# A change to a kernel

A Trainium2 kernel in raw Bass. Each change is traced through the code before it is run; then its result is given, and at the end why.

## The inputs

From the reference program:

~~~python
D_MODEL = 2048
BATCH = 1
SEQ = 256
DEPTH = 2
N_MIXERS = 2
FOX_HEADS = 16
FOX_HEAD_DIM = D_MODEL // FOX_HEADS
RET_HEADS = 8
RET_QK_DIM = D_MODEL // RET_HEADS
RET_V_DIM = 2 * RET_QK_DIM
D_FF = 4 * D_MODEL
Q_BLOCK = 128
RET_CHUNK = 128
RMS_EPS = 1e-6
ROPE_BASE = 10000.0
N_FOX = (DEPTH + 1) // 2
N_RET = DEPTH // 2
kernel_name = "fox_retnet_hybrid_trunk"
_drawn_inputs = setup_inputs
def setup_inputs(seed: int = 0) -> dict:
    key = jax.random.key(seed)
    ks = jax.random.split(key, 24)
    D = D_MODEL
    def w(k, shape, fan_in):
        return jax.random.normal(k, shape, jnp.float32) * (fan_in ** -0.5)
    def gain(k, shape):
        return 1.0 + 0.05 * jax.random.normal(k, shape, jnp.float32)
    fd = FOX_HEADS * FOX_HEAD_DIM
    rk = RET_HEADS * RET_QK_DIM
    rv = RET_HEADS * RET_V_DIM
    return {
        "x": jax.random.normal(ks[0], (BATCH, SEQ, D), jnp.float32),
        "fox_norm": gain(ks[1], (N_FOX, D)),
        "fox_wq": w(ks[2], (N_FOX, D, fd), D),
        "fox_wk": w(ks[3], (N_FOX, D, fd), D),
        "fox_wv": w(ks[4], (N_FOX, D, fd), D),
        "fox_wf": w(ks[5], (N_FOX, D, FOX_HEADS), D),
        "fox_bf": jax.random.uniform(ks[6], (N_FOX, FOX_HEADS), jnp.float32, 1.0, 5.0),
        "fox_wo": w(ks[7], (N_FOX, fd, D), fd),
        "ret_norm": gain(ks[8], (N_RET, D)),
        "ret_wq": w(ks[9], (N_RET, D, rk), D),
        "ret_wk": w(ks[10], (N_RET, D, rk), D),
        "ret_wv": w(ks[11], (N_RET, D, rv), D),
        "ret_wg": w(ks[12], (N_RET, D, rv), D),
        "ret_gn": gain(ks[13], (N_RET, rv)),
        "ret_wo": w(ks[14], (N_RET, rv, D), rv),
        "mlp_norm": gain(ks[15], (DEPTH, D)),
        "mlp_up": w(ks[16], (DEPTH, D, D_FF), D),
        "mlp_down": w(ks[17], (DEPTH, D_FF, D), D_FF),
        "final_norm": gain(ks[18], (D,)),
    }
def setup_inputs(seed=0):
    import zlib
    import numpy as np
    out = dict(_drawn_inputs(seed))
    spreads = {}
    factors = {'ret_gn': 3.155}
    for name, (base, spread) in spreads.items():
        noise = np.random.default_rng([zlib.crc32(name.encode()), seed]).standard_normal(out[name].shape)
        drawn = base * np.exp(spread * noise) if base else spread * noise
        out[name] = __import__('jax').numpy.asarray(drawn.astype(out[name].dtype))
    for name, factor in factors.items():
        out[name] = (out[name] * factor).astype(out[name].dtype)
    return out
~~~

## The kernel

This version passes the check below. Parts that the changes do not touch are left out, as marked.

~~~python
from collections import namedtuple
from contextlib import ExitStack
import concourse.bass as bass
from concourse import mybir
from concourse.alu_op_type import AluOpType as ALU
F32 = mybir.dt.float32
F32R = mybir.dt.float32r
ACT = mybir.ActivationFunctionType
AX_X = mybir.AxisListType.X
P = 128
D = 2048
S = 256
TOKS = S // P
NB = 512
# ... lines 15 to 23 left out
RET_HEADS, RET_QK, RET_V = 8, 256, 512
RET_HALF = RET_HEADS // 2
# ... lines 26 to 153 left out
def list_staged():
    staged, of_turn = QUADS, []
    ups = SUPER * QUADS
    for quads, turns in ((ups, ups), (QUADS, OF_FOUR), (RET_HEADS, 0), (QUADS, OF_FOUR), (ups, ups)):
# ... lines 158 to 180 left out
        before, start = dict(self.base), dict(self.off)
# ... lines 182 to 190 left out
def build_trunk(nc, x, x_t, w_stream, gains, gn, wf, bf, consts, decay, out):
    with ExitStack() as ctx:
# ... lines 193 to 204 left out
        gain = sb("gain", D)
# ... lines 206 to 255 left out
        gate_r = [cut(2048 + t * NB, NB) for t in range(TOKS)]
# ... lines 257 to 259 left out
        gn_t = cut(3840, RET_V)
# ... lines 261 to 304 left out
        gain_in = sem("gain_in")
# ... lines 306 to 322 left out
        table_in = sem("table_in")
# ... lines 324 to 328 left out
        silu_made = pair("silu_made")
# ... lines 330 to 332 left out
        gated = pair("gated")
# ... lines 334 to 342 left out
        t1_out, p7_out = sem("t1_out"), sem("p7_out")
        u_made, v_made, g_made = sem("u_made"), sem("v_made"), sem("g_made")
# ... lines 345 to 349 left out
        qk_park = nc.dram_tensor("qk_park", (RET_HEADS, P, TOKS * NB), F32, kind="Internal").ap()
# ... lines 351 to 396 left out
            load_x(0)
            load_slot(6)
            load_slot(7)
            load_x(1)
            sp.dma_start(wf_raw, wf).then_inc(wf_in, 16)
            for s in range(SLOTS):
                sp.wait_ge(lo_made, SLOTS + s - RAW + 1)
                sp.dma_start(raw[:, s % RAW * SW:(s % RAW + 1) * SW], w_stream[1, s]).then_inc(raw_in[s % RAW], 16)
                if s == 0:
                    sp.dma_start(bias_f, bf).then_inc(bias_in, 16)
                if s == 1:
                    sp.dma_start(const[:, 0:P], consts[:, 0:P]).then_inc(ident_in, 16)
            sp.dma_start(const[:, P:C_END], consts[:, P:C_END]).then_inc(const_in, 16)
            def load_blocks(first, last, before):
                with sp.Fori(first, last) as b:
                    for s in range(SLOTS):
                        sp.wait_ge(lo_made, b * SLOTS + (s - RAW + 1 - before * SLOTS))
                        sp.dma_start(raw[:, s % RAW * SW:(s % RAW + 1) * SW],
                                     w_stream[bass.ds(b, 1), s].rearrange("o p n -> (o p) n")
                                     ).then_inc(raw_in[s % RAW], 16)
            def load_units():
                for u, unit in enumerate(UNITS):
                    for load in range(LOADS_OF[unit.kind]):
                        r, _, taken_from = PLACES[u, load]
                        if u == PAIRS + RET_UNITS and load < RAW_MLP - RAW:
                            sp.wait_ge(mlp_lo, tile_count(wo_unit(1, 1), B11))
                        elif taken_from:
                            sp.wait_ge(mlp_lo, tile_count(taken_from[0], last_tile_of_load(*taken_from)))
                        elif r < RAW:
                            sp.wait_ge(lo_made, FOX_BLOCKS * SLOTS - RAW + r + 1)
                        b, s = block_and_slot(u, load)
                        sp.dma_start(mlp_raw(u, load), w_stream[unit.block + b, s]).then_inc(mlp_raw_in[r], 16)
            load_blocks(2, FOX_BLOCKS, 0)
            load_units()
            sp.wait_ge(scaled_dve, 1)
            sp.dma_start(out[0:P, :], y[:, 0:D]).then_inc(stored, 16)
            for n in range(QUADS - 1):
                sp.wait_ge(scaled_dve, 2 + n)
                c = slice(n * NB, (n + 1) * NB)
                sp.dma_start(out[P:2 * P, c], y[:, D + n * NB:D + (n + 1) * NB]).then_inc(stored, 16)
            sp.wait_ge(stored, 16 * (1 + QUADS))
        @block.gpsimd
        def _(pool):
            pool.memset(wf_split[:, WF_COLS:].bitcast(F32), 0.0).then_inc(zeros_set, 1)
            pool.memset(log_f_group[:, :], 0.0).then_inc(zeros_set, 1)
            fox_staged = QUADS
            mlp_staged = SUPER * QUADS + QUADS
            ret_staged = RET_HEADS + QUADS
            last_use = [0, fox_staged, fox_staged + mlp_staged, fox_staged + mlp_staged + ret_staged]
            def load_gain(n):
                for t in range(TOKS):
                    wait(pool, staged[t], last_use[n])
                pool.dma_start(gain[:, :], gains[n]).then_inc(gain_in, 16)
            pool.wait_ge(lo_made, SLOTS)
            load_gain(0)
            load_gain(1)
            def turn(n):
                pool.wait_ge(turned, n + 1)
                pool.dma_start(park[n], stage_both[:, :]).then_inc(parked, 16)
                pool.wait_ge(parked, 16 * (n + 1))
                wait(pool, turn_out, n)
                rows = park[n].rearrange("(a c) (b k) -> b c a k", a=GRID, b=GRID)
                for g in range(GRID):
                    pool.dma_start(evac_both[g * TB:(g + 1) * TB, :].rearrange("p (a k) -> p a k", a=GRID),
                                   rows[g]).then_inc(fetched, 16)
            for n in range(MLP_NORM_AT):
                turn(n)
            pool.wait_ge(mlp_lo, MLP_TILES)
            def turn_qk(hd):
                pool.wait_ge(qk_turned, hd + 1)
                pool.dma_start(qk_park[hd], evac_both[:, :]).then_inc(qk_parked, 16)
                pool.wait_ge(qk_parked, 16 * (hd + 1))
                wait(pool, score_done, FOX_HEADS + hd)
                rows = qk_park[hd].rearrange("(a c) (b k) -> b c a k", a=GRID, b=GRID)
                for g in range(GRID):
                    pool.dma_start(qkT[g * TB:(g + 1) * TB, :].rearrange("p (a k) -> p a k", a=GRID),
                                   rows[g]).then_inc(qk_fetched, 16)
            def head(hd):
                wait(pool, inner_made, hd)
                wait(pool, gated[1], hd)
# ... lines 477 to 488 stand in the diff
            for n in range(UPS_AT[1], TURNS):
                turn(n)
            load_gain(3)
        @block.tensor
        def _(pe):
            T = Tally("block", "tr0", "tr1", "staged0", "staged1", "group", "ret_head")
            def product(lhs, tok, first, last, fresh=False, banks=acc):
                hi_t, lo_t = lhs
                for s in range(first, last):
                    if s == 0:
                        wait(pe, acc_out[tok], T("block"))
                        if fresh:
                            pe.wait_ge(tr_out[tok], T(f"tr{tok}"))
                    if tok == 0:
                        pe.wait_ge(lo_made, T("block") * SLOTS + (s + 1))
                    for kk in range(PER_SLOT):
                        kt = s * PER_SLOT + kk
                        x_cols = slice(tok * D + kt * P, tok * D + (kt + 1) * P)
                        w_cols = slot_cols(s, kk)
                        pe.matmul(banks[tok][:, :], hi_t[:, x_cols], w_hi[:, w_cols], start=(kt == 0), stop=False)
                        pe.matmul(banks[tok][:, :], hi_t[:, x_cols], w_lo[:, w_cols], start=False, stop=False)
                        m = pe.matmul(banks[tok][:, :], lo_t[:, x_cols], w_hi[:, w_cols], start=False,
                                      stop=(kt == KT - 1))
                    if s == SLOTS - 1:
                        m.then_inc(acc_done[tok], 1)
                    elif tok == TOKS - 1:
                        m.then_inc(w_used, 1)
            def batch(tok, by_act=False, blocks_ago=0):
                if by_act:
                    pe.wait_ge(acc_out[tok], T("block", 1 - blocks_ago))
                else:
                    T.up(f"staged{tok}")
                    pe.wait_ge(staged[tok], T(f"staged{tok}"))
                wait(pe, tr_out[tok], T(f"tr{tok}"))
                for j in range(NB // P):
                    m = pe.transpose(tr[tok][:, j * P:(j + 1) * P], stage[tok][:, j * P:(j + 1) * P], ident)
                m.then_inc(tr_done[tok], 1)
                T.up(f"tr{tok}")
            def run_block(lhs, mid0=None, mid1=None, fresh=False, banks=acc):
                product(lhs, 0, 0, 5, fresh, banks)
                if mid0:
                    mid0()
                product(lhs, 0, 5, 8, banks=banks)
                product(lhs, 1, 0, 4, fresh, banks)
                if mid1:
                    mid1()
                product(lhs, 1, 4, 8, banks=banks)
                T.up("block")
            xT, aT = (xT_hi, xT_lo), (aT_hi, aT_lo)
            pending = lambda: batch(1)
            own = lambda: batch(0)
            pe.wait_ge(warm_set, 1)
            for _ in range(WARM):
                pe.matmul(tr[0][:, 0:S], stage[0][:, 0:P], stage[0][:, 0:S], start=True, stop=True)
            def both_of_slot(banks, s):
                for kk in range(PER_SLOT):
                    kt = s * PER_SLOT + kk
                    if T("block") == 0:
                        pe.wait_ge(xT_made, kt + 1)
                    if T("block") == 0 and s == 0 and kk == 0:
                        pe.wait_ge(half_made, 1)
                    elif kk == 0 or s == 0:
                        pe.wait_ge(lo_made, T("block") * SLOTS + (s + 1))
                    w_cols = slot_cols(s, kk)
                    for tok in range(TOKS):
                        x_cols = slice(tok * D + kt * P, tok * D + (kt + 1) * P)
                        bank = banks[tok]
                        pe.matmul(bank[:, :], xT_hi[:, x_cols], w_hi[:, w_cols], start=(kt == 0), stop=False)
                        pe.matmul(bank[:, :], xT_hi[:, x_cols], w_lo[:, w_cols], start=False, stop=False)
                        m = pe.matmul(bank[:, :], xT_lo[:, x_cols], w_hi[:, w_cols], start=False,
                                      stop=(kt == KT - 1))
                        if kt == KT - 1:
                            m.then_inc(acc_done[tok], 1)
                if s < SLOTS - 1:
                    m.then_inc(w_used, 1)
            def forget_gate():
                pe.wait_ge(wf_made, 1)
                pe.wait_ge(zeros_set, 2)
                z = sc[1][:, 0:S]
                for kt in range(KT):
# ... lines 569 to 796 left out
            def mlp_pair(m, i):
# ... lines 798 to 806 left out
                seven_pair(mlp_unit(m, i), xT if i % 4 < 2 else aT, between, turned=was_normed,
                           heads_done=RET_HEADS * m, end=m == 1 and i == PAIRS - 1, first_turn=first_turn, turns=turns)
# ... lines 809 to 872 left out
        def _(act):
# ... lines 874 to 1118 left out
            def squares_of_o(hd):
                act.wait_ge(mixed, hd + 1)
                for t in range(TOKS):
                    act.activation(gate_r[t], mix[t][:, :], ACT.Square, accum_out=gsum[:, t:t + 1]).then_inc(gsq, 1)
# ... lines 1123 to 1130 left out
            def silu(hd, tok):
                act.wait_ge((e_out, w_out)[tok], UNITS[head_unit(hd) + 1].pairs + 1)
                act.activation(gate_r[tok], ret_parts[2 + tok], ACT.Silu,
                               scale=factor(tok, rstd)).then_inc(silu_made[tok], 1)
# ... lines 1135 to 1343 left out
        def _(dve):
# ... lines 1345 to 1361 left out
            def gained(tok, quad, dst=stage):
                dve.tensor_tensor(dst[tok][:, :], h[:, bass.ds(quad * NB + tok * D, NB)],
                                  gain[:, bass.ds(quad * NB, NB)], ALU.mult).then_inc(staged[tok], 1)
            def mean_squares():
# ... lines 1366 to 1368 left out
                dve.tensor_scalar(mean_eps, mean_sq, 1.0 / D, EPS, ALU.mult, ALU.add).then_inc(mean_made, 1)
                dve.wait_ge(mean_made, T("norm"))
            def norm_for_mixer():
# ... lines 1372 to 1375 left out
                dve.tensor_scalar(rstd_q, rstd, FOX_DIM ** -0.5, None, ALU.mult).then_inc(norm_made, 1)
# ... lines 1377 to 1379 left out
            def x_lo(kt):
# ... lines 1381 to 1383 left out
                dve.scalar_tensor_tensor(lo_cols, in_toks(xT_raw[:, kt * S:(kt + 1) * S]), gain_cols[:, kt:kt + 1],
                                         hi_cols.bitcast(F32), ALU.mult, ALU.subtract).then_inc(xT_made, 1)
# ... lines 1386 to 1419 left out
            def normalised(j):
# ... lines 1421 to 1423 left out
                dve.tensor_scalar(p[:, 0:P], p[:, 0:P], row_inv[:, b:b + 1], None, ALU.mult)
                dve.tensor_scalar(p[:, P:3 * P], p[:, P:3 * P], row_inv[:, b + 1:b + 2], None,
                                  ALU.mult).then_inc(probs_made, 1)
# ... lines 1427 to 1432 left out
            def log_sigmoid():
# ... lines 1434 to 1440 left out
                for t in range(TOKS):
                    f_cols = slice(t * FOX_HEADS, (t + 1) * FOX_HEADS)
                    step(dve.scalar_tensor_tensor(gate_z[:, f_cols], gate_z[:, f_cols], rstd[:, t:t + 1], bias_f,
                                                  ALU.mult, ALU.add))
                dve.scalar_tensor_tensor(gate_a, gate_z, -1.0, gate_z, ALU.mult, ALU.max).then_inc(gate_zed, 1)
# ... lines 1446 to 1448 left out
            def q_and_v(g):
# ... lines 1450 to 1456 left out
                dve.tensor_scalar(negc[:, P:3 * P], sc[0][0:C_ROWS, P:3 * P], -1.0, None, ALU.mult)
                step(dve.tensor_scalar(negc[:, 0:P], sc[0][0:C_ROWS, P:2 * P], -1.0, None, ALU.mult))
                low = slice(LO_ROW, C_ROWS)
                dve.scalar_tensor_tensor(negc[low, P:3 * P], sc[0][low, P:3 * P], -1.0, negc[low, P:3 * P].bitcast(F32),
                                         ALU.mult, ALU.subtract)
                dve.scalar_tensor_tensor(negc[low, 0:P], sc[0][low, P:2 * P], -1.0, negc[low, 0:P].bitcast(F32),
                                         ALU.mult, ALU.subtract).then_inc(cum_out, 1)
# ... lines 1464 to 1553 left out
                dve.wait_ge(acc_out[0], T("block", 1))
                gained(0, n)
                s_low(1, True)
                batch_lo(0, xT_hi, xT_lo, n)
                before_wo_end = SLOTS - RING_AT - RING_FIRST
                for t in range(before_wo_end - 1):
                    lo(u, t)
                add(1, n, mix)
                dve.wait_ge(acc_out[1], T("block", 1))
                gained(1, n)
                for t in range(before_wo_end - 1, 8):
                    lo(u, t)
                batch_lo(1, xT_hi, xT_lo, n)
                norm_for_mlp()
                for t in range(8, 15):
                    lo(u, t)
                turn_blocks(UPS_AT[0])
                lo(u, 15)
            def h_quad(tok, quad):
                return h[:, tok * D + quad * NB:tok * D + (quad + 1) * NB]
            def fold(tok, quad, part, scaled=True):
                if scaled:
                    ins = dve.scalar_tensor_tensor(h_quad(tok, quad), part, inv_ms[:, tok:tok + 1], h_quad(tok, quad),
                                                   ALU.mult, ALU.add)
                else:
                    ins = dve.tensor_tensor(h_quad(tok, quad), part, h_quad(tok, quad), ALU.add)
                ins.then_inc(folded, 1)
                T.up("folded")
            def add_bank(tok, quad, bank, done, out, count, scaled=True):
                dve.wait_ge(done, count)
                dve.wait_ge(folded, T("folded"))
                if scaled:
                    ins = dve.scalar_tensor_tensor(h_quad(tok, quad), bank[:, :], inv_ms[:, tok:tok + 1],
                                                   h_quad(tok, quad), ALU.mult, ALU.add)
                else:
                    ins = dve.tensor_tensor(h_quad(tok, quad), bank[:, :], h_quad(tok, quad), ALU.add)
                ins.then_inc(out, 1)
            def gained_after(tok, quad, out, count, dst=tr):
                dve.wait_ge(out, count)
                gained(tok, quad, dst)
            def turn_blocks(n):
                for t in range(TOKS):
                    dve.wait_ge(staged[t], STAGED[n])
                wait(dve, parked, 16 * n)
                dve.transpose(stage_both[:, :].rearrange("p (b m r) -> p m b r", b=GRID, r=TB),
                              tr_both[:, :].rearrange("p (m b c) -> p m b c", b=GRID, c=TB)).then_inc(turned, 1)
            def turn_lo(n, dst_hi, dst_lo, quad):
                dve.wait_ge(turn_hi_made, n + 1)
                dve.tensor_tensor(in_toks_and_tiles(dst_lo, quad), fetched_tiles,
                                  in_toks_and_tiles(dst_hi, quad).bitcast(F32), ALU.subtract).then_inc(turn_out, 1)
            def turned_sums(n):
                s = [mlp_sums[:, k * 2 * P:(k + 1) * 2 * P].rearrange("p (j a r) -> p j a r", j=2, a=GRID)
                     for k in range(4)]
                (a11, a12), (a21, a22) = ([fetched_tiles[:, t, j:j + 2] for j in (0, 2)] for t in range(TOKS))
                dve.wait_ge(fetched, GRID * 16 * (n + 1))
                step(dve.tensor_tensor(s[S1], a21, a22, ALU.subtract))
                step(dve.tensor_tensor(s[S2], a11, s[S1], ALU.subtract))
                dve.tensor_tensor(s[S3], a11, a21, ALU.subtract)
                dve.tensor_tensor(s[S4], a12, s[S2], ALU.subtract).then_inc(s_made, 1)
            def sum_to(dst, bank, part, done, out, count):
                dve.wait_ge(done, count)
                dve.tensor_tensor(dst, bank[:, :], part, ALU.add).then_inc(out, 1)
            def low_v(hd, tok, src):
                dve.wait_ge(v_hi_made[tok], hd + 1)
                dve.scalar_tensor_tensor(v_lo[tok], src, rstd[:, tok:tok + 1], v_hi[tok].bitcast(F32),
                                         ALU.mult, ALU.subtract).then_inc((x_out, v_low_made)[tok], 1)
            def low_v0_and_sum(hd):
                u = head_unit(hd) + 1
                low_v(hd, 0, banks_of(u)[0][:, :])
                sum_to(ret_parts[1], banks_of(u)[1], ret_parts[1], z_done, z_out, UNITS[u].pairs + 1)
            def low_v1(hd):
                low_v(hd, 1, ret_parts[1])
            def mean_of_o(hd):
                dve.wait_ge(gsq, TOKS * (hd + 1))
                dve.tensor_scalar(gmean, gsum, 1.0 / RET_V, EPS, ALU.mult, ALU.add).then_inc(gmean_made, 1)
            def inverse_of_o(hd):
                dve.wait_ge(groot_made, hd + 1)
                dve.reciprocal(grstd, groot).then_inc(grstd_made, 1)
            def gate_sum(hd, tok):
                u = head_unit(hd) + 1
# ... lines 1634 to 1642 stand in the diff
                dve.tensor_tensor(parts[1], parts[0], mix[0][:, :], ALU.subtract).then_inc(u_made, 1)
            def v_part(u, parts):
                wait_used(dve, u, TAU1)
                dve.wait_ge(u_made, UNITS[u].sevens + 1)
                dve.tensor_tensor(parts[2], mix[1][:, :], parts[1], ALU.subtract).then_inc(v_made, 1)
            def g_part(u, parts):
                dve.wait_ge(p7_out, UNITS[u].sevens + 1)
                dve.wait_ge(v_made, UNITS[u].sevens + 1)
                dve.tensor_tensor(parts[3], parts[2], parts[3], ALU.subtract).then_inc(g_made, 1)
            def tau13(u):
                r11, r12, r22 = (mlp_raw(u, load) for load in range(3))
                wait_landed(dve, u, 1)
                dve.tensor_tensor(r11, r11, r12, ALU.add).then_inc(sum_made, 1)
                wait_landed(dve, u, 2)
                dve.tensor_tensor(r12, r12, r22, ALU.add).then_inc(sum_made, 1)
            def tau2(u):
                r11, r22 = mlp_raw(u, 0), mlp_raw(u, 2)
                dve.tensor_tensor(r11, r11, r22, ALU.add).then_inc(sum_made, 1)
            def tau4(u):
                r11, r21 = mlp_raw(u, 0), mlp_raw(u, 3)
                dve.tensor_tensor(r11, r11, r21, ALU.add).then_inc(sum_made, 1)
            def seven_pair(u, now, was, quad, p_quad, hd=None, normed=False, new_sums=0, end=False, turn=None,
                           own_turn=0):
                unit = UNITS[u]
                dst = (xT_hi, xT_lo) if was == "normed" else (aT_hi, aT_lo)
                q, done = unit.sevens, unit.pairs
                _, u_sum, v_sum, g_sum = mlp_parts
                up = now == "up"
                scaled = now == "down"
                was_plain, was_up, was_normed, was_head = (was == k for k in ("plain up", "up", "normed", "head"))
                was_residual = was in ("down", "wo", "normed")
                by_pe = was_normed and now == "up"
                was_scaled = was == "down" or was_normed and now == "down"
                was_late = u - 1 in LATE
                late_norm = was_normed and was_late
                if was_residual and not was_late:
                    add_bank(1, p_quad, acc[1], z_done, z_out, done, was_scaled)
                lo(u, B11)
                tau13(u)
                if was_normed and not end and not late_norm:
                    gained_after(1, p_quad, z_out, done)
                lo(u, TAU1)
                tau2(u)
                if turn is not None and not was_plain and not late_norm:
                    turn_blocks(turn)
                lo(u, TAU3)
                if was_late:
                    add_bank(0, p_quad, acc[0], x_done, x_out, done, was_scaled)
                    add_bank(1, p_quad, acc[1], z_done, z_out, done, was_scaled)
                if late_norm and not end:
                    dve.wait_ge(gain_in, T("norm") * 16)
                    gained_after(0, p_quad, x_out, done)
                    gained_after(1, p_quad, z_out, done)
                lo(u, B21)
                if late_norm and turn is not None:
                    turn_blocks(turn)
                if was_head:
                    mean_of_o(hd)
                if was_head:
                    inverse_of_o(hd)
                lo(u, TAU2)
                tau4(u)
                if was_up:
                    dve.wait_ge(turned, turn + 1)
                    sum_to(tr[0], sc[0], v_sum, e_done, e_out, done)
                if was_residual:
                    add_bank(0, p_quad + 1, sc[0], e_done, e_out, done, was_scaled)
                if was_head:
                    gate_sum(hd, 0)
                lo(u, B22)
                if was_up:
                    sum_to(tr[1], sc[1], g_sum, w_done, w_out, done)
                if was_residual:
                    add_bank(1, p_quad + 1, sc[1], w_done, w_out, done, was_scaled)
                if was_head:
                    gate_sum(hd, 1)
                if by_pe:
                    dve.wait_ge(parked, 16 * (turn + 1))
                if was_normed and not end:
                    gained_after(0, p_quad + 1, e_out, done, stage if by_pe else tr)
                lo(u, TAU4)
                if was_normed and not end:
                    gained_after(1, p_quad + 1, w_out, done, stage if by_pe else tr)
                if turn is not None and not by_pe:
# ... lines 1727 to 1735 stand in the diff
                lo(u, 10)
                if by_pe:
                    batch_lo(0, *dst, p_quad + 1)
                v_part(u, mlp_parts)
                if new_sums and not late_norm:
                    turned_sums(turn)
                if turn is not None and not late_norm:
                    turn_lo(turn, *dst, p_quad)
                lo(u, 11)
                g_part(u, mlp_parts)
                lo(u, 12)
                if by_pe:
                    batch_lo(1, *dst, p_quad + 1)
                if new_sums and not late_norm:
                    s_low(new_sums, was_normed)
                if was_normed and up:
                    norm_for_mlp()
                if was_head:
                    batch_lo(0, aT_hi, aT_lo, QUADS - 1)
                    batch_lo(1, aT_hi, aT_lo, QUADS - 1)
                lo(u, 13)
                if late_norm and turn is not None:
                    turned_sums(turn)
                    turn_lo(turn, *dst, p_quad)
                dve.wait_ge(g_made, q + 1)
                if not up:
                    fold(1, quad, u_sum, scaled)
                lo(u, 14)
                if not up:
                    fold(0, quad + 1, v_sum, scaled)
                lo(u, 15)
                if late_norm and new_sums:
                    s_low(new_sums, was_normed)
                if not up:
                    fold(1, quad + 1, g_sum, scaled)
                lo(u, 16)
                lo(u, 17)
                if turn is not None and not by_pe and not late_norm:
                    turn_lo(turn + 1, *dst, p_quad + 1)
                if up:
                    wait(dve, turned, own_turn)
                    sum_to(tr[1], acc[1], u_sum, z_done, z_out, done + 1)
                elif u not in LATE:
                    add_bank(0, quad, acc[0], x_done, x_out, done + 1, scaled)
                lo(u, 18)
                if late_norm and turn is not None:
                    turn_lo(turn + 1, *dst, p_quad + 1)
                if normed and u not in LATE:
                    dve.wait_ge(gain_in, T("norm") * 16)
                    gained_after(0, quad, x_out, done + 1)
            def mlp_pair(m, i):
                was = ("plain up" if m == 0 and i == 1 else "normed" if i in (0, PAIRS - 1)
                       else "up" if (i - 1) % 4 < 2 else "down")
                new_sums = (0, X_SUMS_OF_MLP - 1)[m] + 1 + (i - 1) // 4 + 1 if (i - 1) % 4 == 0 else 0
                if m == 0 and i == PAIRS - 1:
                    new_sums = X_SUMS_OF_RET
                seven_pair(mlp_unit(m, i), "up" if i % 4 < 2 else "down", was, i % 2 * 2, (i - 1) % 2 * 2,
                           normed=m == 0 and i >= PAIRS - 2, new_sums=new_sums, end=m == 1 and i == PAIRS - 1,
                           turn=turn_of_pair(m, i), own_turn=UPS_AT[m] + i // 4 * QUADS + i % 4 * 2)
            def rotated(hd, tok):
                dve.wait_ge(qk_out[tok], hd + 1)
                e = evac[tok][:, :].rearrange("p (m f d) -> p m f d", m=2, f=2)
                o = stage[tok][:, :].rearrange("p (m f d) -> p m f d", m=2, f=2)
                r = [rot[:, k * S:(k + 1) * S].rearrange("p (m d) -> p m d", m=2) for k in range(4)]
                cos, sin = (const[:, c + tok * P:c + (tok + 1) * P].unsqueeze(1).broadcast_to([P, 2, P])
                            for c in (C_COS, C_SIN))
                dve.tensor_tensor(r[0], e[:, :, 0, :], cos, ALU.mult)
                dve.tensor_tensor(r[1], e[:, :, 1, :], sin, ALU.mult)
                dve.tensor_tensor(r[2], e[:, :, 0, :], sin, ALU.mult)
                step(dve.tensor_tensor(r[3], e[:, :, 1, :], cos, ALU.mult))
                dve.tensor_tensor(o[:, :, 0, :], r[0], r[1], ALU.subtract)
                dve.tensor_tensor(o[:, :, 1, :], r[2], r[3], ALU.add).then_inc(rotated_made, 1)
            def turn_qk_blocks(hd):
                dve.wait_ge(rotated_made, TOKS * (hd + 1))
                dve.transpose(evac_both[:, :].rearrange("p (b m r) -> p m b r", b=GRID, r=TB),
                              stage_both[:, :].rearrange("p (m b c) -> p m b c", b=GRID, c=TB)).then_inc(qk_turned, 1)
            def decayed(hd):
                dve.wait_ge(score_done, FOX_HEADS + hd + 1)
                dve.wait_ge(table_in, hd * 32 + 32)
                step(dve.tensor_tensor(inner, tr[0][:, 0:3 * P], decay_t, ALU.mult))
                step(dve.tensor_copy(inner_hi, inner))
                dve.tensor_tensor(inner_lo, inner, inner_hi.bitcast(F32), ALU.subtract).then_inc(inner_made, 1)
            def query_key_block(hd):
                u = head_unit(hd)
                done = UNITS[u].pairs
                if hd == 0:
                    add_bank(1, QUADS - 2, acc[1], z_done, z_out, done)
                    lo(u, 0)
                    gained_after(1, QUADS - 2, z_out, done)
                    lo(u, 1)
                    turn_blocks(RET_NORM_AT + 2)
                    for t in range(2, 6):
                        lo(u, t)
                    add_bank(0, QUADS - 1, sc[0], e_done, e_out, done)
                    add_bank(1, QUADS - 1, sc[1], w_done, w_out, done)
                    dve.wait_ge(parked, 16 * (RET_NORM_AT + 3))
                    gained_after(0, QUADS - 1, e_out, done, stage)
                    lo(u, 6)
                    gained_after(1, QUADS - 1, w_out, done, stage)
                    lo(u, 7)
                elif hd == RET_HALF:
                    add_bank(1, QUADS - 2, acc[1], z_done, z_out, done, scaled=False)
                    for t in range(6):
                        lo(u, t)
                    add_bank(0, QUADS - 1, sc[0], e_done, e_out, done, scaled=False)
                    lo(u, 6)
                    add_bank(1, QUADS - 1, sc[1], w_done, w_out, done, scaled=False)
                    lo(u, 7)
                else:
                    lo(u, 0)
                    lo(u, 1)
                    lo(u, 2)
                    lo(u, 3)
                    mean_of_o(hd - 1)
                    lo(u, 4)
                    inverse_of_o(hd - 1)
                    lo(u, 5)
                    gate_sum(hd - 1, 0)
# ... lines 1854 to 1859 stand in the diff
                turned, quad = ((xT_hi, xT_lo), QUADS - 1) if hd == 0 else ((aT_hi, aT_lo), hd % RET_HALF - 1)
                new_sums = hd % RET_HALF == 1
                turns = hd % RET_HALF and not new_sums
                lo(u, B11)
                if hd == 0:
                    turn_lo(RET_NORM_AT + 2, xT_hi, xT_lo, QUADS - 2)
# ... lines 1866 to 1871 stand in the diff
                tau2(u)
                if turns:
                    batch_lo(0, *turned, quad)
                lo(u, TAU3)
                if turns:
                    batch_lo(1, *turned, quad)
                if new_sums:
                    s_sums(aT_hi, aT_lo, ret_sums, ret_parts)
                lo(u, B21)
                if hd == 0:
                    norm_for_mixer()
                lo(u, TAU2)
                tau4(u)
                lo(u, B22)
                rotated(hd, 0)
                lo(u, TAU4)
                dve.wait_ge(rotated_made, TOKS * hd + 1)
                rotated(hd, 1)
                lo(u, 7)
                turn_qk_blocks(hd)
                if new_sums:
                    s_low(A_SUMS_OF_RET + hd // RET_HALF, False, ret_sums)
                lo(u, 8)
                lo(u, 9)
                lo(u, 10)
                u_part(u, ret_parts)
                lo(u, 11)
                v_part(u, ret_parts)
                lo(u, 12)
                g_part(u, ret_parts)
                for t in range(13, 18):
                    lo(u, t)
                low_v0_and_sum(hd)
                decayed(hd)
                low_v1(hd)
                lo(u, 18)
            def wo_pair(half, n):
                u = wo_unit(half, n)
                if n == 0:
                    seven_pair(u, "wo", "head", 0, 0, hd=half * RET_HALF + RET_HALF - 1, normed=half == 1)
                elif half == 0:
                    seven_pair(u, "wo", "wo", 2, 0)
                else:
                    seven_pair(u, "wo", "normed", 2, 0, normed=True, new_sums=X_SUMS_OF_MLP, turn=MLP_NORM_AT)
            adds_before_mlp()
            first_pair()
            for i in range(1, PAIRS):
                mlp_pair(0, i)
            for half in range(2):
                for hd in range(half * RET_HALF, (half + 1) * RET_HALF):
                    query_key_block(hd)
                    value_gate_pair(hd)
                for n in range(QUADS // 2):
                    wo_pair(half, n)
            for i in range(PAIRS):
                mlp_pair(1, i)
            def final_gain(t, n):
                c = slice(t * D + n * NB, t * D + (n + 1) * NB)
                return dve.tensor_tensor(y[:, c], h[:, c], gain[:, n * NB:(n + 1) * NB], ALU.mult)
            done = UNITS[-1].pairs + 1
            add_bank(1, QUADS - 2, acc[1], z_done, z_out, done)
            dve.wait_ge(gain_in, 16 * 4)
            dve.wait_ge(mlp_lo, len(ALL_TILES))
            for t in range(TOKS):
                dve.wait_ge((x_out, z_out)[t], done)
                for n in range(QUADS - 1):
                    final_gain(t, n)
            dve.wait_ge(squared, T("norm") * TOKS * QUADS + TOKS * (QUADS - 1))
            of_three = sumsq.rearrange("p (t n) -> p t n", t=TOKS)[:, :, 0:QUADS - 1]
            step(dve.tensor_reduce(mean_tok, of_three, AX_X, ALU.add))
            dve.tensor_scalar(mean_eps_tok, mean_tok, 1.0 / D, EPS, ALU.mult, ALU.add).then_inc(mean_made, 1)
            for t in range(TOKS):
                col = slice(t, t + 1)
                add_bank(t, QUADS - 1, sc[t], (e_done, w_done)[t], (e_out, w_out)[t], done)
                dve.wait_ge((e_out, w_out)[t], done)
                step(final_gain(t, QUADS - 1))
                dve.wait_ge(root_made, T("mixer_norm", 1 + t))
                dve.reciprocal(rstd_tok[:, col], root_tok[:, col]).then_inc(norm_made, 1)
                dve.wait_ge(norm_made, T("mixer_norm", 1 + t))
                pieces = [slice(0, D)] if t == 0 else [slice(D + n * NB, D + (n + 1) * NB) for n in range(QUADS - 1)]
                for c in pieces:
                    dve.tensor_scalar(y[:, c], y[:, c], rstd_tok[:, col], None, ALU.mult).then_inc(scaled_dve, 1)
# ... lines 1954 to 1978 left out
        for hd in range(half * RET_HALF, (half + 1) * RET_HALF):
# ... lines 1980 to 1989 left out
def shape_constants():
# ... lines 1991 to 2007 left out
    log_gamma = np.log1p(-np.exp2(-5.0 - np.arange(RET_HEADS, dtype=np.float64)))
    diff = (i[None, :] - i[:, None]).astype(np.float64)
    decay = np.zeros((RET_HEADS, P, 3 * P), np.float32)
    for hd in range(RET_HEADS):
# ... lines 2012 to 2016 left out
def kernel(x, fox_norm, fox_wq, fox_wk, fox_wv, fox_wf, fox_bf, fox_wo, ret_norm, ret_wq, ret_wk, ret_wv,
# ... lines 2018 to 2024 left out
    arrays = {
# ... lines 2026 to 2033 left out
        "gn": np.ascontiguousarray(rows(a(ret_gn)[0].reshape(RET_HEADS, RET_V))),
# ... lines 2035 to 2045 left out
~~~

## The check

Each version is built for the chip and then run in the instruction-level simulator with its race detector on. The run must end, and the outputs must be finite and agree with the reference within bounds. A version can fail by a data race, a semaphore race, a deadlock, NaN or inf, wrong values, a read of memory that it has not written, or a refusal by the build. The simulator fills memory that was never written with NaN and refuses most reads of bytes that still belong to an earlier tile.

## Change 1, to the kernel above

~~~diff
--- before.py
+++ after.py
@@ -477,12 +477,9 @@
                 pool.dma_start(decay_t, decay[hd]).then_inc(table_in, 16)
                 pool.dma_start(gn_t, gn[hd]).then_inc(table_in, 16)
                 turn_qk(hd)
-                pool.wait_ge(table_in, hd * 32 + 32)
-                for t in range(TOKS):
-                    pool.wait_ge(silu_made[t], hd + 1)
-                    pool.tensor_tensor(gate_r[t], gate_r[t], gn_t, ALU.mult).then_inc(gated[t], 1)
             for hd in range(RET_HEADS):
                 head(hd)
+            pool.wait_ge(gated[1], RET_HEADS)
             load_gain(2)
             for n in range(MLP_NORM_AT, UPS_AT[1]):
                 turn(n)
@@ -1634,9 +1631,13 @@
                 sum_to(ret_parts[2 + tok], banks_of(u)[2 + tok], ret_parts[2 + tok], (e_done, w_done)[tok],
                        (e_out, w_out)[tok], UNITS[u].pairs + 1)
             def gated_out(hd, tok):
-                dve.wait_ge(gated[tok], hd + 1)
                 dve.wait_ge(o_out, TOKS * (hd + 1))
                 dve.tensor_tensor(stage[tok][:, :], evac[tok][:, :], gate_r[tok], ALU.mult).then_inc(staged[tok], 1)
+            def weighted_gate(hd, tok):
+                dve.wait_ge(silu_made[tok], hd + 1)
+                dve.wait_ge(table_in, hd * 32 + 32)
+                dve.tensor_tensor(gate_r[tok], gate_r[tok], gn_t, ALU.mult).then_inc(gated[tok], 1)
+                dve.wait_ge(gated[tok], hd + 1)
             def u_part(u, parts):
                 wait_used(dve, u, TAU2)
                 dve.wait_ge(t1_out, UNITS[u].sevens + 1)
@@ -1727,9 +1728,11 @@
                     turn_blocks(turn + 1)
                 lo(u, 7)
                 if was_head:
+                    weighted_gate(hd, 0)
                     gated_out(hd, 0)
                 lo(u, 8)
                 if was_head:
+                    weighted_gate(hd, 1)
                     gated_out(hd, 1)
                 lo(u, 9)
                 u_part(u, mlp_parts)
@@ -1854,6 +1857,7 @@
                     lo(u, 6)
                     gate_sum(hd - 1, 1)
                     lo(u, 7)
+                    weighted_gate(hd - 1, 0)
                     gated_out(hd - 1, 0)
             def value_gate_pair(hd):
                 u = head_unit(hd) + 1
@@ -1866,6 +1870,7 @@
                     batch_lo(0, *turned, quad)
                     batch_lo(1, *turned, quad)
                 if hd % RET_HALF:
+                    weighted_gate(hd - 1, 1)
                     gated_out(hd - 1, 1)
                 tau13(u)
                 lo(u, TAU1)
~~~

### Trace

1. The hunks, in order.
 - Pool `head(hd)`: drops `pool.wait_ge(table_in, hd * 32 + 32)`, two waits on `silu_made[t]`, and two in-place multiplies of `gate_r[t]` by `gn_t` with their `gated[t]` increments.
 - Pool after the head loop: adds `pool.wait_ge(gated[1], RET_HEADS)` before `load_gain(2)`.
 - DVE `gated_out`: drops `dve.wait_ge(gated[tok], hd + 1)`.
 - DVE: new `weighted_gate(hd, tok)` with waits on `silu_made[tok]` and `table_in`, a multiply into `gate_r[tok]`, an increment of `gated[tok]`, and a wait on it.
 - `seven_pair`: calls it before each `gated_out(hd, tok)`.
 - `query_key_block`: calls `weighted_gate(hd - 1, 0)`. `value_gate_pair`: calls `weighted_gate(hd - 1, 1)`.

2. Names and legality. `gn_t`, `gate_r`, `silu_made`, `gated` and `table_in` are made in `build_trunk`, outside the engine bodies, and no printed DVE function rebinds them. `gate_r[t] = cut(2048 + t * NB, NB)` covers columns 2048..2559 and 2560..3071; `gn_t = cut(3840, RET_V)` covers 3840..4351. Within that numbering they are disjoint, each 512 wide. VectorE takes two tensor inputs from SBUF; Pool accepted the same operands, and the Trainium skill (GPSIMD engine) says Pool has no PSUM access, so none of them is in PSUM. The output equals one input exactly, element for element, and a two-tensor op has no split-half mode, so the in-place form is sound. The printed uses of `gate_r` and `gn_t` take the whole partition range, so the inputs start in one quadrant.

3. Is each call made exactly once per head and token, with matching counts? By hand, with `RET_HALF` = 4:
 - Head 0: `query_key_block(1)` takes the final `else`, giving `weighted_gate(0, 0)`, `gated[0]` = 1. `value_gate_pair(1)` has 1 % 4 nonzero, giving `weighted_gate(0, 1)`, `gated[1]` = 1.
 - Heads 1 and 2 follow from heads 2 and 3.
 - Head 3: `wo_pair(0, 0)` calls `seven_pair` with `hd` = 0 * 4 + 3 = 3 and `was` = "head", giving both tokens, counts 4.
 - `query_key_block(4)` takes the `hd == RET_HALF` branch and `value_gate_pair(4)` has 4 % 4 = 0, so neither repeats head 3.
 - Heads 4 to 6 follow from 5 to 7, and head 7 from `wo_pair(1, 0)` with `hd` = 7. Counts end at 8.
 Each wait `gated[tok] >= hd + 1` meets its own increment, and Pool's last wait for 8 is reachable.

4. Could the DVE read `gn_t` before the row lands? Head `hd` issues two table DMAs, `decay[hd]` and `gn[hd]`, 16 each. For head 0 the target is 32, for head 3 it is 128, for head 7 it is 256. Could increments of the next head's DMAs fill that count early? The next pair is issued after `wait(pool, gated[1], hd)`, so at most 32 * (hd + 1) has been issued when the DVE waits for that number. The Trainium skill (DMA: Bandwidth & Descriptors) warns that DMAs in flight sharing a semaphore can make an intermediate count meaningless; here the target is the full total of everything issued, so both have landed. The same count was already taken by `decayed(hd)` earlier on this queue.

5. Could `gn[hd+1]` overwrite `gn_t` while head `hd` is still multiplied? Head 1's DMA waits `gated[1] >= 1`, incremented by token 1's multiply on completion. Token 0's multiply is also finished by then, because `weighted_gate(0, 0)` itself waits for `gated[0] >= 1` before the DVE goes on. At head 4 the bar is `gated[1] >= 4`, met in `wo_pair(0, 0)`. `decay_t` is guarded separately by `wait(pool, inner_made, hd)`, which stays.

6. Is there a cycle? Pool `head(hd)` now stops at its top for `gated[1] >= hd`, a DVE increment. For hd = 1 that comes in `value_gate_pair(1)`, before `tau13(u)`. What does the DVE need to get there? It needs `silu_made` of head 0 and `table_in >= 32`, the latter from Pool's head 0, already issued. Does it need anything from Pool's head 1? Pool's head 1 supplies `table_in` 64 and `qk_fetched`; the DVE waits for 64 in `decayed(1)`, after `turn_qk_blocks(1)`, which follows `weighted_gate(0, 1)`. So Pool is released before the DVE asks. The old Pool needed its own token 1 multiply finished at the same spot.

7. Does `silu_made` come without help from further DVE work? `silu(hd, tok)` waits for `(e_out, w_out)[tok]` at `pairs + 1`, which `gate_sum(hd, tok)` increments through `sum_to`. In `query_key_block(1)` both `gate_sum(0, 0)` and `gate_sum(0, 1)` precede `weighted_gate(0, 0)`. In `seven_pair` they stand after `tau4` and after `lo(u, B22)`, both before `lo(u, 7)`. Other ACT steps between are left out. The old DVE was held at the same statement by `gated[tok]`, which followed from `silu_made[tok]`, so the needed ACT progress is identical.

8. Access order on `gate_r[tok]`. ACT writes squares, then SiLU; the DVE waits `silu_made[tok] >= hd + 1`, multiplies, and waits on completion. `gated_out` reads next. The Trainium skill (VectorE) says the DRAIN does not make a same-engine read-after-write safe; the closing `dve.wait_ge(gated[tok], hd + 1)` is the semaphore that does. The removed wait in `gated_out` has thus moved to the line before each call; all four call sites have it.

9. Can ACT's next `squares_of_o(hd + 1)` hit `gate_r` while it is read? It waits `mixed >= hd + 2`. PE's lines for `mixed` are left out. The last reader is still `gated_out` at the same place on the same queue, and the new multiply is complete before that reader begins, so the change adds no later access to `gate_r`.

10. Waits lost by Pool. The `table_in` and `silu_made` waits guarded only the removed multiplies. For what followed, `head(hd + 1)` keeps its `gated[1]` wait, which implies them. `load_gain(2)` formerly came after head 7's multiply in program order; the new wait for 8 restores that. Is it too late for the norm? `gained_after(0, ...)` in `wo_pair(1, 0)` or later waits for `gain_in` after `lo(u, 18)`, while `gated[1]` = 8 comes before `lo(u, 9)` of that pair. `turn(MLP_NORM_AT)` belongs to `wo_pair(1, 1)`, later still.

11. Values: the product order is unchanged, `gate_r * gn_t` first, then `evac * gate_r`, in fp32. The `ret_gn` factor of 3.155 makes a missed weighting visible, but step 3 shows it applied once for each head and token.

12. Forecast: no fault was found. The riskiest access is the DVE's read of `gn_t` against Pool's next `gn[hd]` DMA, closed by `wait(pool, gated[1], hd)` together with the wait at the end of `weighted_gate`. What remains uncertain is the left-out use of `gated` or of these columns on other engines. The version should pass.

Verdict before the run: it passes the check (chance of passing: 93 in 100).

### Result

The version passed the check. It also gave the right result on a Trainium2 chip.

## Why change 1 passed

A near version failed with a data race:

~~~text
RaceCondition: Single-core race (core 0)
WRITE(gain) without proper synchronization with prior op READ(gain) which is DVE instruction #1454, but this WRITE is only synchronized with DVE instructions through #1450. The current op is SDMA packets on SWDGE queue 0 (qPoolDynamic) engines 0,1,2,3,4,5,6,7,8,9,10,11,12,13,14,15 (#153 on engine 0).
Prior Instruction I-21686 : DVE TensorTensor wait:S[t1_out]>=25 out=[dt.float32@gain_set+512:[[2048, 128], [1, 512]]] in=[dt.float32@gain_set:[[2048, 128], [1, 512]], dt.float32@mix0_set:[[512, 128], [1, 512]]] op=AluOpType.subtract  update:S[u_made]++1
[cut]
~~~

From that version to this one:

~~~diff
--- before.py
+++ after.py
@@ -480,4 +480,5 @@
             for hd in range(RET_HEADS):
                 head(hd)
+            pool.wait_ge(gated[1], RET_HEADS)
             load_gain(2)
             for n in range(MLP_NORM_AT, UPS_AT[1]):
~~~

The change could most easily have broken at `load_gain(2)`. The near version's message shows that the `gain` bytes carry other data in the retention phase. DVE #1454 reads `gain_set` and writes `gain_set+512`, subtracting `mix0_set`. That is the form of `u_part`, `dve.tensor_tensor(parts[1], parts[0], mix[0][:, :], ALU.subtract)`, called with `ret_parts`. Which head it serves is not printed; the last is likely.

`load_gain` waits on `staged` only up to `last_use[2]`, which sums `fox_staged` and `mlp_staged` and leaves out `ret_staged`. So it says nothing about the heads. Without the added line, Pool passes `turn_qk(7)` and starts the DMA while later readers remain, likely with `qk_turned` as its last DVE order (through #1450).

In the starting kernel, Pool's `silu_made[t]` waits for the last head held the load back. `silu` itself reads `ret_parts[2 + tok]`. Here `pool.wait_ge(gated[1], RET_HEADS)` does that work. The eighth `gated[1]` increment is on `weighted_gate(7, 1)`, which follows `u_part`, `low_v1` and both `gate_sum` calls in DVE order and waits for SiLU; token 0's SiLU was waited for earlier. The deciding rule, that the DMA's write must be ordered after the last read of those bytes, comes from the message and the code.

The trace in hindsight. The forecast was right. Step 10 decided it: it saw that the added wait for 8 restores the order of `load_gain(2)` after head 7. Its reason was incomplete, because it never connected `ret_parts` with `gain`.

Step 10 is false in "guarded only the removed multiplies": the `silu_made` waits of the last head also kept `load_gain(2)` off the `gain` bytes. Step 12 named the `gn_t` read as riskiest; the near run failed on `gain`.

Steps 2 and 9 rested partly on left-out lines, the `cut` helper and the PE lines for `mixed`. The pass settles those doubts for the simulator, and the chip run gave the right result.

To carry over. When compute with its waits is taken off a queue, check each later DMA on that queue for buffers those waits protected, including a buffer lent to other data under another name.
